# A change to a kernel

A Trainium2 kernel in Tile. Each change is traced through the code before it is run; then its result is given, and at the end why.

## The inputs

From the reference program:

~~~python
D_MODEL = 2048
BATCH = 1
SEQ = 256
DEPTH = 1
DEC_BATCH = 8
DEC_SEQ = 8
PAST_LEN = 2048
PAGE_SIZE = 128
D_CONV = D_MODEL // 2
D_SSM = D_MODEL - D_CONV
CONV_WIDTH = 31
SSM_GROUP_CH = 16
N_SSM_GROUPS = D_SSM // SSM_GROUP_CH
SSM_STATE = 64
D_FF = ((8 * D_MODEL // 3 + 255) // 256) * 256
D_IN = 2 * D_CONV + D_SSM
EPS = 1e-6
DT_MIN = 1e-3
DT_MAX = 1e-1
kernel_name = "hymba_conformer_conv_s5_decode_step"
_first_inputs = setup_inputs
_narrow_inputs = setup_inputs
~~~

The reference program's inputs, by name, type and shape:

~~~text
x_prompt: float32 [1, 256, 2048]
x_sample: float32 [8, 8, 2048]
state_conv: float32 [1, 8, 30, 1024]
state_ssm_re: float32 [1, 8, 64, 64]
state_ssm_im: float32 [1, 8, 64, 64]
norm_mix: float32 [1, 2048]
w_in: float32 [1, 2048, 3072]
conv_w: float32 [1, 31, 1024]
conv_b: float32 [1, 1024]
conv_ln_g: float32 [1, 1024]
conv_ln_b: float32 [1, 1024]
ssm_A_re: float32 [1, 64, 64]
ssm_A_im: float32 [1, 64, 64]
ssm_log_dt: float32 [1, 64]
ssm_B_re: float32 [1, 64, 64, 16]
ssm_B_im: float32 [1, 64, 64, 16]
ssm_C_re: float32 [1, 64, 16, 64]
ssm_C_im: float32 [1, 64, 16, 64]
ssm_D: float32 [1, 1024]
w_glu: float32 [1, 1024, 1024]
gnorm_conv: float32 [1, 1024]
gnorm_ssm: float32 [1, 1024]
w_out: float32 [1, 2048, 2048]
norm_ffn: float32 [1, 2048]
w_ffn_gate: float32 [1, 2048, 5632]
w_ffn_up: float32 [1, 2048, 5632]
w_ffn_down: float32 [1, 5632, 2048]
norm_final: float32 [2048]
~~~

## The kernel

This version passes the check below. Parts that the changes do not touch are left out, as marked.

~~~python
import math
from contextlib import ExitStack, contextmanager
import concourse.bass as bass
import concourse.tile as tile
from concourse import mybir
from concourse._compat import with_exitstack
F32 = mybir.dt.float32
F32R = mybir.dt.float32r
I32 = mybir.dt.int32
AF = mybir.ActivationFunctionType
OP = mybir.AluOpType
PSUM = bass.MemoryType.PSUM
DRAM = bass.MemoryType.DRAM
NTOK = 320
EPS = 1e-6
MAGIC = 12582912.0
BASE = 1000000
ORDER = (("c", 0), ("s", 0), ("s", 1), ("c", 1), ("c", 2), ("c", 3))
S0, S1 = (8 * ORDER.index(("s", i)) + 8 for i in range(2))
POST_STEP = 0.0
E_CONVY = 7
PLAN = [("v", 0, 4, 0.0),("pre", 0, 4, 4),("v", 1, 5, 1.0),("pre", 1, 5, 6),("v", 2, 6, 2.0),("pre", 2, 6, 8),("v", 3, 7, 3.0),("pre", 3, 7, 10),("v", 4, 8, 4.0),("pre", 4, 8, 12),("v", 5, 9, 5.0),("pre", 5, 9, 14),("w", 0, 11, 12),("e", 0, 16, 8),("v", 6, 16, 9),("pre", 6, 16, 16),("w", 1, 16, 14),("e", 1, 17, 9),("e", 2, 17, 9),("e", 3, 17, 9),("scan", 0, 18, 10),("v", 7, 19, 10),("pre", 7, 19, 17),("post", 0, 19, 19),("w", 2, 19, 15),("post", 1, 20, 20),("w", 3, 20, 16),("post", 2, 21, 21),("w", 4, 21, 22),("post", 3, 22, 22),("w", 5, 22, 23),("e", 4, 24, 10),("e", 5, 25, 10),("e", 6, 26, 10),("e", 7, 27, 10),("scan", 1, 28, 11),("post", 4, 29, 31),("w", 6, 29, 28),("post", 5, 30, 32),("w", 7, 30, 29),("post", 6, 31, 33),("post", 7, 32, 34)]
J_CONV = 4
J_LN = 9
P_LN = 50
SEQ = ("glu", "ssm", "conv")
P_GELU = 16
P_STATES = 6
P_CONV = 60
DMA_AHEAD = 6
RAW_BUFS = 4
ET = 6
VW = 3
N_UBUF = 5
PREP_AHEAD = 2
@with_exitstack
def kernel_body(ctx: ExitStack, tc: tile.TileContext,
                       x_prompt, x_sample, state_conv, state_ssm_re, state_ssm_im,
                       norm_mix, w_in, conv_w, conv_b, conv_ln_g, conv_ln_b,
                       ssm_A_re, ssm_A_im, ssm_log_dt, ssm_B_re, ssm_B_im, ssm_C_re, ssm_C_im,
                       ssm_D, w_glu, gnorm_conv, gnorm_ssm, w_out, norm_ffn, w_ffn_gate,
                       w_ffn_up, w_ffn_down, norm_final,
                       y_prompt, y_sample, ncv_p, nre_p, nim_p, ncv_s, nre_s, nim_s):
    nc = tc.nc
    V, A, G, T, SP = nc.vector, nc.scalar, nc.gpsimd, nc.tensor, nc.sync
    SLOT = 1000
    P_LO = [G] * 8 + [V] * 24 + [G, V] * 28
    @contextmanager
    def when(slot):
        old = tc.cur_priority
        tc.cur_priority = int(BASE + slot * SLOT)
        yield
        tc.cur_priority = old
    const = ctx.enter_context(tc.tile_pool(name="const", bufs=1))
    rawp = ctx.enter_context(tc.tile_pool(name="rawp", bufs=RAW_BUFS))
    hlp = ctx.enter_context(tc.tile_pool(name="hlp", bufs=3))
    bigp = ctx.enter_context(tc.tile_pool(name="bigp", bufs=1))
    tmp = ctx.enter_context(tc.tile_pool(name="tmp", bufs=4))
    dram = ctx.enter_context(tc.tile_pool(name="dram", bufs=1, space=DRAM))
    psm = ctx.enter_context(tc.tile_pool(name="psm", bufs=5, space=PSUM))
    pss = ctx.enter_context(tc.tile_pool(name="pss", bufs=2, space=PSUM))
    def mm_tile():
        return psm.tile([128, NTOK], F32, tag="mm", name="mm")
    def sx_tile(shape):
        return pss.tile(shape, F32, tag="sx", name="sx")
    def cx_tile(shape):
        return pss.tile(shape, F32, tag="cx", name="cx", bufs=1)
    class Group:
        def __init__(self, srcs, nk, rhs, done, rows=False, cols=False):
            self.srcs, self.nk, self.rhs, self.done = srcs, nk, rhs, done
            self.rows, self.cols = rows, cols
# ... lines 72 to 75 left out
    def add_group(*a, **kw):
        g = Group(*a, **kw)
        groups.append(g)
        for k0 in range(0, g.nk, 2):
            subs.append((g, k0))
    def emit_dma(i):
        g, k0 = subs[i]
        r = rawp.tile([128, 2, 512], F32, tag="raw", name="raw")
        for w, row0, col0, n, off in g.srcs:
            if g.rows:
                for kk in range(2):
                    src = w[row0 + (k0 + kk) * 128:row0 + (k0 + kk + 1) * 128, col0:col0 + n]
                    SP.dma_start(r[:, kk, off:off + n], src.rearrange("(g c) n -> c g n", c=16))
                continue
            SP.dma_start(r[:, :, off:off + n],
                         w[row0 + k0 * 128:row0 + (k0 + 2) * 128, col0:col0 + n]
                         .rearrange("(k p) n -> p k n", p=128))
        raws[i] = r
    def emit_prep(i):
        g, k0 = subs[i]
        src = raws.pop(i)
        hi = hlp.tile([128, 2, 512], F32R, tag="hi", name="hi")
        lo = hlp.tile([128, 2, 512], F32R, tag="lo", name="lo")
        dh, dl, dhf = hi, lo, hi.bitcast(F32)
        if g.cols:
            src = src.rearrange("p k (m g c) -> p (k m) c g", g=8, c=16)
            dh, dl, dhf = (x.rearrange("p k (m c g) -> p (k m) c g", g=8, c=16)
                           for x in (dh, dl, dhf))
        A.activation(dh, src, AF.Copy)
        lo_engine(i).tensor_tensor(dl, src, dhf, op=OP.subtract)
        hls[i] = (hi, lo)
    def lo_engine(i):
        return P_LO[i] if i < len(P_LO) else V
    def run_slot(i):
        with when(i - DMA_AHEAD):
            emit_dma(i)
        with when(i - PREP_AHEAD):
            emit_prep(i)
        g, k0 = subs[i]
        hi, lo = hls.pop(i)
        if k0 == 0:
            g.ps = []
        last = k0 + 2 >= g.nk
        for m in range(4):
            with when(i + 0.2 * m):
                if k0 == 0:
                    g.ps.append(mm_tile())
                ps = g.ps[m]
                for kk in range(2):
                    k = k0 + kk
                    xh, xl = g.rhs(k)
                    wh, wl = hi[:, kk, m * 128:(m + 1) * 128], lo[:, kk, m * 128:(m + 1) * 128]
                    T.matmul(ps, wh, xh, start=(k == 0), stop=False)
                    T.matmul(ps, wh, xl, start=False, stop=False)
                    T.matmul(ps, wl, xh, start=False, stop=(k == g.nk - 1))
            if last:
                with when(i - 3):
                    g.done(m, ps)
    ident = const.tile([128, 128], F32, name="ident")
    ii = tmp.tile([128, 128], I32, tag="t", name="ii")
    G.iota(ii, pattern=[[1, 128]], base=0, channel_multiplier=-1)
    V.tensor_scalar(ident, ii, 0.0, None, op0=OP.is_equal)
    dmask = const.tile([128, 16], F32, name="dmask")
    im = tmp.tile([128, 16], I32, tag="t", name="im")
    G.iota(im, pattern=[[-1, 16]], base=0, channel_multiplier=1)
    V.tensor_scalar(dmask, im, 112.0, None, op0=OP.is_equal)
    ones1k = const.tile([128, 128], F32, name="ones1k")
    V.memset(ones1k, 1.0 / 1024.0)
    big = bigp.tile([128, 2, 16, NTOK], F32R, tag="big40", name="xhl")
    xh, xl = big[:, 0], big[:, 1]
    xTd = dram.tile([128, 16, NTOK], F32, name="xTd")
    tok = [(0, 128, x_prompt[0, 0:128, :]), (128, 128, x_prompt[0, 128:256, :]),
           (256, 64, x_sample.rearrange("b t d -> (b t) d"))]
    def r_tile(name):
        return const.tile([128, NTOK], F32, name=name, tag="R", bufs=2)
# ... lines 151 to 153 left out
    PV = const.tile([128, 72], F32, name="PV")
    convw = const.tile([128, 8, 31], F32, name="convw")
    def pv(i):
        return PV[:, i:i + 1]
    NMIX, NFFN, CB, LNG, LNB, GNC, GNS = 0, 16, 32, 40, 48, 56, 64
    cpool = ctx.enter_context(ExitStack())
    convp = cpool.enter_context(tc.tile_pool(name="convp", bufs=1))
    spool = ctx.enter_context(ExitStack())
    s5 = spool.enter_context(tc.tile_pool(name="s5", bufs=1))
    convy = convp.tile([128, 8, NTOK], F32, name="convy")
    def sm_tile(shape, name):
        return s5.tile(shape, F32, name=name, tag="sm", bufs=4)
    pvn = tmp.tile([56, 128], F32, tag="t", name="pvn")
    dummy = const.tile([1, 2], F32, name="dummy")
# ... lines 168 to 170 left out
    xearly = bigp.tile([128, 3, 1536], F32, tag="h20", name="xearly")
# ... lines 172 to 175 left out
    def load_x(cb):
        c0, n = xcols[cb]
        if c0 < 1536:
            t = xearly.rearrange("p b c -> p (b c)")[:, 3 * c0:3 * (c0 + n)]
        else:
            t = convp.tile([128, 1536], F32, name="xb", tag="uexp", bufs=2)
        t = t.rearrange("p (j c) -> p j c", j=3)
        SP.dma_start(t[:, 0:2, :], xpv[:, :, c0:c0 + n])
        SP.dma_start(t[:64, 2, :], xsv[:, c0:c0 + n])
        xview[cb] = t
    nmn = tmp.tile([16, 128], F32, tag="t", name="nmn")
    cwn = convp.tile([31, 1024], F32, name="cwn", tag="uexp", bufs=2)
    def load_params():
        r0 = 0
        for src, n in pv_rows[1:]:
            SP.dma_start(pvn[r0:r0 + n], src.rearrange("l (r c) -> (l r) c", c=128))
            r0 += n
        SP.dma_start(cwn, conv_w[0])
    ssq = const.tile([128, 3, 5], F32, name="ssq")
    V.memset(ssq, 1.0)
    warm = sx_tile([128, 128])
    def x_block(cb):
        c0, w = xcols[cb]
        t = xview[cb]
        for kk in range(w // 128):
            k = c0 // 128 + kk
            with when(k / 2 - 2):
                ps = (cx_tile if k % 3 == 2 else sx_tile)([128, NTOK])
                for j, (t0, n, _) in enumerate(tok):
                    T.transpose(ps[:, t0:t0 + n], t[:n, j, kk * 128:(kk + 1) * 128], ident[:n, :n])
                if k == 0:
                    p = sx_tile([128, 16])
                    T.transpose(p, nmn, ident[:16, :16])
                    V.tensor_copy(PV[:, 0:16], p)
                A.activation(xh[:, k, :], ps, AF.Copy, scale=pv(NMIX + k))
                V.scalar_tensor_tensor(xl[:, k, :], ps, pv(NMIX + k), xh[:, k, :].bitcast(F32),
                                       op0=OP.mult, op1=OP.subtract)
                xr = convy[:, k % 8, :]
                nc.any.tensor_copy(xr, ps)
            with when(k):
                SP.dma_start(xTd[:, k, :], xr)
        with when(10):
            for j, (t0, n, _) in enumerate(tok):
                scr = s5.tile([128, 512], F32, name="sqx", tag="pt1")
                A.activation(scr[:n, :w], t[:n, j, :], AF.Square, accum_out=ssq[:n, j, cb:cb + 1])
    def channel_vectors():
        with when(13):
            pvp = tmp.tile([56, 128], F32, tag="t", name="pvp")
            V.tensor_copy(pvp.rearrange("r (c g) -> r c g", g=8),
                          pvn.rearrange("r (g c) -> r c g", g=8))
            p = sx_tile([128, 56])
            T.transpose(p, pvn, ident[:56, :56])
            V.tensor_copy(PV[:, 16:64], p[:, 0:48])
            p = sx_tile([128, 56])
            T.transpose(p, pvp, ident[:56, :56])
            V.tensor_copy(PV[:, 64:72], p[:, 48:56])
            for h in range(2):
                ps = sx_tile([128, 4, 31])
                for c in range(4):
                    T.transpose(ps[:, c, :], cwn[:, (4 * h + c) * 128:(4 * h + c + 1) * 128],
                                ident[:31, :31])
                V.tensor_copy(convw[:, 4 * h:4 * h + 4, :], ps)
        with when(11):
            x_rstd()
    def newton_rsqrt(dst, v, t):
        V.tensor_scalar(dst.bitcast(I32), v.bitcast(I32), -0.5, 1597463007.0,
                        op0=OP.mult, op1=OP.add)
        for _ in range(4):
            V.tensor_tensor(t, dst, dst, op=OP.mult)
            V.scalar_tensor_tensor(t, t, -0.5, v, op0=OP.mult, op1=OP.mult)
            V.scalar_tensor_tensor(dst, t, 1.5, dst, op0=OP.add, op1=OP.mult)
    def rstd_bcast(dst, v):
        g, t = (tmp.tile([128, 3], F32, name=n, tag="rt", bufs=4) for n in ("rg", "rt"))
        newton_rsqrt(g, v, t)
        ps = sx_tile([128, NTOK])
        for j, (t0, n, _) in enumerate(tok):
            T.matmul(ps[:, t0:t0 + n], g[:n, j:j + 1].to_broadcast([n, 128]), ident[:n, :n],
                     start=True, stop=True)
        V.tensor_copy(dst, ps)
    def token_mean(src, n_ch):
        ps = sx_tile([128, 3])
        for j, (t0, n, _) in enumerate(tok):
            T.matmul(ps[:n, j:j + 1], src[:, t0:t0 + n], ones1k[:, 0:1], start=True, stop=True)
        v = tmp.tile([128, 3], F32, name="rv", tag="rt", bufs=4)
        V.memset(v[64:128, 2:3], 1.0)
        V.tensor_scalar(v[:, 0:2], ps[:, 0:2], 1024.0 / n_ch, EPS, op0=OP.mult, op1=OP.add)
        V.tensor_scalar(v[:64, 2:3], ps[:64, 2:3], 1024.0 / n_ch, EPS, op0=OP.mult, op1=OP.add)
        return v
    def x_rstd():
        v = tmp.tile([128, 3], F32, name="rv", tag="rt", bufs=4)
        V.reduce_sum(v, ssq, axis=mybir.AxisListType.X)
        V.tensor_scalar(v, v, 1.0 / 2048.0, EPS, op0=OP.mult, op1=OP.add)
        rstd_bcast(Rmix, v)
    ubufs = [convp.tile([128, 30 + NTOK], F32, name=f"ubuf{i}") for i in range(N_UBUF)]
    for u in ubufs:
        G.memset(u[:, 0:30], 0.0)
    ysum = convp.tile([128, NTOK], F32, name="ysum")
    sc_dram = state_conv[0].rearrange("b t c -> (b t) c")
    us_ = {}
    def conv_chunk(c):
        u = us_[c]
        stn = convp.tile([120, 2, 128], F32, name="stn", bufs=2)
        SP.dma_start(stn, sc_dram[:, c * 128:(c + 1) * 128]
                     .rearrange("(h r) c -> r h c", h=2))
        ue = convp.tile([128, 40, 38], F32, name="ue", tag="uexp", bufs=2)
        v = bass.AP(tensor=u.tensor, offset=u.offset, ap=[list(u.ap[0]), [8, 32], [1, 38]])
        A.activation(ue[:, 0:32, :], v, AF.Copy)
        A.activation(ue[:, 32:40, 30:38], u[:, 286:350].rearrange("p (b t) -> p b t", t=8),
                     AF.Copy)
        pc = cx_tile([128, 368])
        ps = pc[:, 0:240].rearrange("p (h r) -> p h r", h=2)
        for h in range(2):
            T.transpose(ps[:, h, :], stn[:, h, :], ident[:120, :120])
        A.activation(ue[:, 32:40, 0:30], ps.rearrange("p h (b t) -> p (h b) t", t=30), AF.Copy)
        ps = pc[:94, 240:368]
        T.transpose(ps, u[:, 256:350], ident)
        uo = convp.tile([94, 128], F32, name="uo", bufs=2)
        A.activation(uo, ps, AF.Copy)
        SP.dma_start(ncv_p[0, 0, :, c * 128:(c + 1) * 128], uo[0:30])
        SP.dma_start(ncv_s[0, :, 22:30, c * 128:(c + 1) * 128], uo[30:94])
        with when(P_CONV + 2 * c):
            yv = convy[:, c, :].rearrange("p (r t) -> p r t", t=8)
            V.tensor_scalar(yv, ue[:, :, 0:8], convw[:, c, 0:1], pv(CB + c),
                            op0=OP.mult, op1=OP.add)
            for k in range(1, 31):
                V.scalar_tensor_tensor(yv, ue[:, :, k:k + 8], convw[:, c, k:k + 1], yv,
                                       op0=OP.mult, op1=OP.add)
        if c == 0:
            G.tensor_copy(ysum, convy[:, 0, :])
        else:
            G.tensor_tensor(ysum, ysum, convy[:, c, :], op=OP.add)
    us = bigp.tile([128, 5248], F32, tag="h20", name="us")
    uall = us[:, 0:2624].rearrange("p (g j) -> p g j", g=64)
    S = us[:, 2624:5248].rearrange("p (r q j) -> p r q j", r=2, q=32)
    st0 = S[:, :, :, 33:41]
    Bb = us[:, 1312:2336].rearrange("p (r q c) -> p r q c", r=2, q=32)
    ud = dram.tile([8, 8, 128, 41], F32, name="ud")
    yd = dram.tile([1024, NTOK], F32, name="yd")
    KTd = dram.tile([8, 15, 16, 128], F32, name="KTd")
    pw = s5.tile([128, 9, 2, 32], F32, name="pw")
    CT = s5.tile([128, 2, 32, 16], F32, name="CT")
    Sn = s5.tile([128, 2, 32, 8], F32, name="Sn")
    hbd = s5.tile([128, 4, 2, 2, 41], F32, name="hbd")
    s_ins = [s5.tile([128, 8, 41], F32, name=f"s_in{i}") for i in range(2)]
    APr = s5.tile([128, 6, 32], F32, name="APr")
    APi = s5.tile([128, 6, 2, 32], F32, name="APi")
    Cblk = [s5.tile([128, 4, 2, 2, 16], F32, name=f"cblk{i}") for i in range(2)]
    def cmul(eng, outr, outi, ar, ai, br, bi, t1, t2):
        eng.tensor_tensor(outr, ar, br, op=OP.mult)
        eng.tensor_tensor(t1, ai, bi, op=OP.mult)
        eng.tensor_tensor(outi, ar, bi, op=OP.mult)
        eng.tensor_tensor(t2, ai, br, op=OP.mult)
        eng.tensor_tensor(outr, outr, t1, op=OP.subtract)
        eng.tensor_tensor(outi, outi, t2, op=OP.add)
    def vexp(out, v, t, p_, ki):
        V.tensor_scalar(v, v, -87.0, 88.0, op0=OP.max, op1=OP.min)
        V.tensor_scalar(t, v, 1.4426950408889634, MAGIC, op0=OP.mult, op1=OP.add)
        V.tensor_scalar(t, t, MAGIC, None, op0=OP.subtract)
        V.scalar_tensor_tensor(v, t, -0.693359375, v, op0=OP.mult, op1=OP.add)
        V.scalar_tensor_tensor(v, t, 2.12194440e-4, v, op0=OP.mult, op1=OP.add)
        V.tensor_scalar(ki, t, 127.0, 8388608.0, op0=OP.add, op1=OP.mult)
        V.tensor_scalar(p_, v, 1.0 / 40320.0, None, op0=OP.mult)
        for c in (1.0 / 5040, 1.0 / 720, 1.0 / 120, 1.0 / 24, 1.0 / 6, 0.5, 1.0):
            V.scalar_tensor_tensor(p_, p_, c, v, op0=OP.add, op1=OP.mult)
        V.scalar_tensor_tensor(out, p_, 1.0, ki.bitcast(F32), op0=OP.add, op1=OP.mult)
    an = [sm_tile([32, 128], f"an{i}") for i in range(2)]
    ld = s5.tile([32, 2], F32, name="ld")
    def s5_load():
        SP.dma_start(an[0], ssm_A_re[0].rearrange("(q g) p -> q (g p)", g=2))
        SP.dma_start(an[1], ssm_A_im[0].rearrange("(q g) p -> q (g p)", g=2))
        SP.dma_start(ld, ssm_log_dt[0].rearrange("(q g) -> q g", g=2))
    def s5_load2():
        braw = s5.tile([128, 2, 32, 16], F32, tag="et", name="braw", bufs=ET)
        cn = [s5.tile([128, 8, 64], F32, name=f"cn{i}", tag="et", bufs=ET) for i in range(2)]
# ... lines 350 to 360 left out
    def s5_params():
# ... lines 362 to 365 left out
        for i in range(3):
            T.transpose(ps[:, i, :], dtn if i == 2 else an[i], ident[:32, :32])
        prm = s5.tile([128, 1024], F32, name="prm", tag="vw", bufs=VW)
        P = s5p["P"] = prm[:, 0:512].rearrange("p (i q) -> p i q", q=32)
# ... lines 370 to 375 left out
        V.tensor_tensor(v, dt, Ar, op=OP.mult)
# ... lines 377 to 379 left out
        V.tensor_tensor(th, dt, Ai, op=OP.mult)
        V.tensor_scalar(m, th, 1.0 / math.pi, MAGIC, op0=OP.mult, op1=OP.add)
        V.tensor_scalar(m, m, MAGIC, None, op0=OP.subtract)
        for c in (3.140625, 9.67502593994140625e-4, 1.509957990978376432e-7):
            V.scalar_tensor_tensor(th, m, -c, th, op0=OP.mult, op1=OP.add)
        V.tensor_scalar(t, m, 0.5, MAGIC, op0=OP.mult, op1=OP.add)
        V.tensor_scalar(t, t, MAGIC, None, op0=OP.subtract)
        V.scalar_tensor_tensor(t, t, -2.0, m, op0=OP.mult, op1=OP.add)
        V.tensor_tensor(t, t, t, op=OP.mult)
        V.tensor_scalar(t, t, -2.0, 1.0, op0=OP.mult, op1=OP.add)
        V.tensor_tensor(mag, mag, t, op=OP.mult)
# ... lines 391 to 394 left out
        V.tensor_tensor(z2, r2, r2, op=OP.mult)
# ... lines 396 to 399 left out
        V.scalar_tensor_tensor(s2, s2, 1.0, r2, op0=OP.add, op1=OP.mult)
# ... lines 401 to 405 left out
        V.tensor_tensor(den, Ar, Ar, op=OP.mult)
        V.tensor_tensor(t1, Ai, Ai, op=OP.mult)
        V.tensor_tensor(den, den, t1, op=OP.add)
        V.reciprocal(den, den)
        V.tensor_scalar(nr, a1[:, 0, :], 1.0, None, op0=OP.subtract)
        ni = a1[:, 1, :]
        V.tensor_tensor(kr, nr, Ar, op=OP.mult)
        V.tensor_tensor(t1, ni, Ai, op=OP.mult)
        V.tensor_tensor(kr, kr, t1, op=OP.add)
        V.tensor_tensor(kr, kr, den, op=OP.mult)
        V.tensor_tensor(kim, ni, Ar, op=OP.mult)
        V.tensor_tensor(t2, nr, Ai, op=OP.mult)
        V.tensor_tensor(kim, kim, t2, op=OP.subtract)
        V.tensor_tensor(kim, kim, den, op=OP.mult)
        V.memset(pw[:, 8, 0, :], 1.0)
        V.memset(pw[:, 8, 1, :], 0.0)
        cmul(V, pw[:, 6, 0], pw[:, 6, 1], pw[:, 7, 0], pw[:, 7, 1], pw[:, 7, 0], pw[:, 7, 1],
             w1[:, 0, 0], w1[:, 1, 0])
        for lo_, n, by in ((4, 2, 6), (0, 4, 4)):
            o, s_ = slice(lo_, lo_ + n), slice(lo_ + n, lo_ + 2 * n)
            b0 = pw[:, by, 0][:, None, :].to_broadcast([128, n, 32])
            b1 = pw[:, by, 1][:, None, :].to_broadcast([128, n, 32])
            cmul(V, pw[:, o, 0], pw[:, o, 1], pw[:, s_, 0], pw[:, s_, 1], b0, b1,
                 w1[:, 0, :n], w1[:, 1, :n])
        q8 = s5.tile([128, 6, 2, 32], F32, name="q8", tag="pt1")
        V.tensor_copy(q8[:, 0], pw[:, 0])
        cmul(V, q8[:, 1, 0], q8[:, 1, 1], pw[:, 0, 0], pw[:, 0, 1], pw[:, 0, 0], pw[:, 0, 1],
             w1[:, 0, 0], w1[:, 1, 0])
        b0 = q8[:, 1, 0][:, None, :].to_broadcast([128, 2, 32])
        b1 = q8[:, 1, 1][:, None, :].to_broadcast([128, 2, 32])
        cmul(V, q8[:, 2:4, 0], q8[:, 2:4, 1], q8[:, 0:2, 0], q8[:, 0:2, 1], b0, b1,
             w1[:, 0, :2], w1[:, 1, :2])
        for i in (4, 5):
            p = q8[:, i - 1]
            cmul(V, q8[:, i, 0], q8[:, i, 1], p[:, 0], p[:, 1], p[:, 0], p[:, 1],
                 w1[:, 0, 0], w1[:, 1, 0])
        V.tensor_copy(APr, q8[:, :, 0])
        V.tensor_scalar(APi[:, :, 0], q8[:, :, 1], -1.0, None, op0=OP.mult)
        V.tensor_copy(APi[:, :, 1], q8[:, :, 1])
    def s5_params2():
        kr, kim = s5p["P"][:, 10, :], s5p["P"][:, 11, :]
        z = sm_tile([112, 128], "zr")
        G.memset(z, 0.0)
        for i in range(2):
            G.memset(Cblk[i], 0.0)
            G.memset(s_ins[i][:, :, 32:33], 0.0)
        G.memset(S[:, :, :, 0:1], 0.0)
        G.memset(hbd, 0.0)
        for b in range(8):
            SP.dma_start(KTd[b, 8:15], z)
        braw, cn, stn = s5_load2()
        krb = kr[:, :, None].to_broadcast([128, 32, 16])
        kib = kim[:, :, None].to_broadcast([128, 32, 16])
        tb = s5.tile([128, 2, 512], F32, name="tb", tag="vw", bufs=VW)
        tb0 = tb[:, 0].rearrange("p (q c) -> p q c", q=32)
        tb1 = tb[:, 1].rearrange("p (q c) -> p q c", q=32)
        cmul(G, Bb[:, 0], Bb[:, 1], krb, kib, braw[:, 0], braw[:, 1], tb0, tb1)
        up = s5.tile([64, 2, 32, 16], F32, name="up", tag="vw", bufs=VW)
        for r in range(2):
            for h in range(2):
                ps = sx_tile([64, 4, 128])
                for k in range(4):
                    T.transpose(ps[:, k, :], cn[r][:, 4 * h + k, :], ident)
                for g2, dst in enumerate((CT[:64], up)):
                    A.activation(dst[:, r, 16 * h:16 * h + 16, :]
                                 .rearrange("p (k q) c -> p k q c", k=4),
                                 ps.rearrange("p k (q g c) -> p k q g c", q=4, g=2)[:, :, :, g2, :],
                                 AF.Copy, scale=-1.0 if r else 1.0)
        SP.dma_start(CT[64:128], up)
        for r in range(2):
            ps = sx_tile([128, 2, 128])
            for h in range(2):
                T.transpose(ps[:, h, :], stn[r][h], ident)
            A.activation(st0[:, r].rearrange("p (h q) b -> p h b q", h=2),
                         ps.rearrange("p h (b q) -> p h b q", b=8), AF.Copy)
    def v_engine(b):
        return V if b % 2 else G
    def w_engine(b):
        return G
    Vt, Et, Wt = {}, {}, {}
    def cmul_block(e, o, x, y, shape, op0, op1):
        for r in range(2):
            t = s5.tile(shape, F32, name="pt1", tag="pt1")
            e.tensor_tensor(o[:, :, r], x(0), y(r), op=OP.mult)
            e.tensor_tensor(t, x(1), y(1 - r), op=OP.mult)
            e.tensor_tensor(o[:, :, r], o[:, :, r], t, op=op1 if r else op0)
    def pool_v(b):
        v = s5.tile([128, 4, 2, 8, 16], F32, name="vw", tag="vw", bufs=VW)
        Vt[b] = v
        qs = slice(4 * b, 4 * b + 4)
        def pb(r):
            return pw[:, 1:9, r, qs].rearrange("p s q -> p q s")[:, :, :, None].to_broadcast([128, 4, 8, 16])
        def bb(r):
            return Bb[:, r, qs, :][:, :, None, :].to_broadcast([128, 4, 8, 16])
        cmul_block(v_engine(b), v, pb, bb, [128, 4, 8, 16], OP.subtract, OP.add)
    def pool_w(b):
        w = s5.tile([128, 4, 2, 8, 16], F32, name="vw", tag="vw", bufs=VW)
        Wt[b] = w
        qs = slice(4 * b, 4 * b + 4)
        def pb(r):
            return pw[:, 0:8, r, qs].rearrange("p s q -> p q s")[:, :, :, None].to_broadcast([128, 4, 8, 16])
        def cb(r):
            return CT[:, r, qs, :][:, :, None, :].to_broadcast([128, 4, 8, 16])
        cmul_block(w_engine(b), w, pb, cb, [128, 4, 8, 16], OP.add, OP.subtract)
    def s5_cblk(b):
        cb = Cblk[b % 2]
        qs = slice(4 * b, 4 * b + 4)
        for g2 in range(2):
            sl = slice(64 * g2, 64 * g2 + 64)
            A.activation(cb[sl, :, :, g2, :], CT[sl, :, qs, :].rearrange("p r q c -> p q r c"), AF.Copy)
    def s5_pre(b):
        v = Vt[b]
        if b == E_CONVY:
            e = convy.rearrange("p c n -> p (c n)")[:, 1280:2304]
            e = e.rearrange("p (q r n) -> p q r n", q=4, r=2)
        else:
            e = s5.tile([128, 4, 2, 128], F32, name="et", tag="et", bufs=ET)
        Et[b] = e
        for h in range(2):
            ps = sx_tile([128, 4, 128])
            for i in range(4):
                T.transpose(ps[:, i, :], v[:, 2 * h + i // 2, i % 2].rearrange("p s c -> p (s c)"), ident)
            A.activation(e[:, 2 * h:2 * h + 2].rearrange("p q r n -> p (q r) n"), ps, AF.Copy)
        cb = Cblk[b % 2]
        ps = sx_tile([128, 128])
        for q in range(4):
            for r in range(2):
                T.matmul(ps[32 * q:32 * q + 32, :], cb[:, q, r].rearrange("p g c -> p (g c)"),
                         v[:, q, r].rearrange("p s c -> p (s c)"), start=(r == 0), stop=(r == 1))
        ks = sm_tile([128, 128], "ks")
        A.activation(ks, ps, AF.Copy)
        kt_out(b, ks)
    def s_in_evac(b, ps):
        s = s_ins[b % 2]
        for j0, n, t0 in ((0, 32, 0), (33, 8, 256)):
            V.tensor_tensor(s[:, :, j0:j0 + n].rearrange("p s j -> p j s"),
                            ps[:, t0:t0 + 8 * n].rearrange("p (j s) -> p j s", s=8),
                            Rmix[:, t0:t0 + 8 * n].rearrange("p (j s) -> p j s", s=8), op=OP.mult)
        o = ud[b]
        SP.dma_start(o.rearrange("s c n -> c s n"), s)
        SP.dma_start(uall[:, 8 * b:8 * b + 8, :].rearrange("p g j -> p (g j)"),
                     o.rearrange("s (c g) j -> (s c) (g j)", g=8))
    def s5_e(b):
        e = Et.pop(b)
        ps = sx_tile([128, 4, 2, 41])
        for q in range(4):
            for g2 in range(2):
                for r in range(2):
                    T.matmul(ps[64 * g2:64 * g2 + 64, q, r, :], e[:, q, r, 64 * g2:64 * g2 + 64],
                             uall[:, 8 * b + 2 * q + g2, :], start=True, stop=True)
        psv = ps.rearrange("p q r j -> p r q j")
        qs = slice(4 * b, 4 * b + 4)
        A.activation(S[:, :, qs, 1:33], psv[:, :, :, 0:32], AF.Copy)
        A.activation(Sn[:, :, qs, :], psv[:, :, :, 33:41], AF.Copy)
    def scan_step(*parts):
        ws = [s5.tile([128, 2, *dst.shape[1:]], F32, name="scw", tag="scw", bufs=2)
              for dst, src, ar, ai in parts]
        for w, (dst, src, ar, ai) in zip(ws, parts):
            V.tensor_tensor(w[:, 0], src, ar, op=OP.mult)
            V.tensor_tensor(w[:, 1], src[:, ::-1], ai, op=OP.mult)
        for i in range(2):
            for w, (dst, src, ar, ai) in zip(ws, parts):
                V.tensor_tensor(dst, dst, w[:, i], op=OP.add)
    def powers(i, h, n):
        qs = slice(8 * h, 8 * h + 8)
        return (APr[:, i, None, qs, None].to_broadcast([128, 2, 8, n]),
                APi[:, i, :, qs, None].to_broadcast([128, 2, 8, n]))
    def s5_scan(h):
        Ps = [(k, S[:, :, 8 * k:8 * k + 8, 1:33].rearrange("p r q (b i) -> p r q b i", i=4))
              for k in (2 * h, 2 * h + 1)]
        for i in range(1, 4):
            scan_step(*((P[:, :, :, :, i], P[:, :, :, :, i - 1], *powers(0, k, 8)) for k, P in Ps))
        for i in range(3):
            d = 1 << i
            scan_step(*((P[:, :, :, d:8, 3], P[:, :, :, 0:8 - d, 3], *powers(3 + i, k, 8 - d))
                        for k, P in Ps))
        for i in range(3):
            scan_step(*((P[:, :, :, 1:8, i], P[:, :, :, 0:7, 3], *powers(i, k, 7)) for k, P in Ps))
    def s5_sample_states():
        for h in range(2):
            scan_step(*((Sn[:, :, 8 * k:8 * k + 8], st0[:, :, 8 * k:8 * k + 8], *powers(0, k, 8))
                        for k in (2 * h, 2 * h + 1)))
# ... lines 588 to 605 left out
    def kt_out(b, ks):
        dbc = sm_tile([128, 128], "dbc")
        SP.dma_start(dbc, bass.AP(tensor=ssm_D.tensor, offset=ssm_D.offset + 128 * b,
                                  ap=[[0, 128], [1, 128]]))
        dm = sm_tile([128, 8, 16], "dm")
        G.tensor_tensor(dm, dbc.rearrange("p (g c) -> p g c", g=8),
                        dmask[:, None, :].to_broadcast([128, 8, 16]), op=OP.mult)
        ps = sx_tile([128, 128])
        T.transpose(ps, ks, ident)
        kt = sm_tile([128, 128], "kt")
        V.tensor_tensor(kt, ps, dm.rearrange("p g c -> p (g c)"), op=OP.add)
        SP.dma_start(KTd[b, 0:8], kt)
    def make_t(b):
        ts_ = load_t(b)
        t2 = s5.tile([128, 8, 8, 16], F32, name="t2", tag="et", bufs=ET)
        A.activation(t2, ts_.rearrange("p t g c -> p g t c"), AF.Copy)
        Tt[b] = t2
    def load_t(b):
        ts_ = s5.tile([128, 8, 8, 16], F32, name="tst", tag="et", bufs=ET)
        SP.dma_start(ts_, bass.AP(tensor=KTd.tensor, offset=KTd.offset + b * 15 * 2048,
                                  ap=[[128, 128], [2048, 8], [1, 128]]))
        return ts_
    def s5_hbd(b):
        for g2 in range(2):
            sl = slice(64 * g2, 64 * g2 + 64)
            A.activation(hbd[sl, :, :, g2, :], S[sl, :, 4 * b:4 * b + 4, :]
                         .rearrange("p r q j -> p q r j"), AF.Copy)
    def s5_post(b, prio):
# ... lines 634 to 636 left out
        for q in range(4):
            with when(prio + POST_STEP * q):
                for r in range(2):
                    T.matmul(ps[:, 2 * q:2 * q + 2, :].rearrange("p g j -> p (g j)"),
# ... lines 641 to 647 left out
        y5 = s5.tile([128, 8, 40], F32, name="y5", bufs=2)
# ... lines 649 to 652 left out
    def open_g():
        spool.close()
        gst = cpool.enter_context(ExitStack())
        gp = gst.enter_context(tc.tile_pool(name="gp", bufs=1))
        late["gp"] = gp
        late["ge"] = gp.tile([128, 8, NTOK], F32, name="ge")
        late[halves[1]] = gp.tile([128, 2, 8, NTOK], F32R, name="half2")
    def open_mid():
        mid = bigp.tile([128, 2, 2, 8, NTOK], F32R, tag="big40", name="mid")
        late["gehl"], late[halves[0]] = mid[:, 0], mid[:, 1]
    def sums(name, n=2):
        t = convp.tile([128, n, NTOK], F32, name=name, tag="uexp", bufs=2)
        return [t[:, i] for i in range(n)]
    C0 = 2.0 * math.sqrt(2.0 / math.pi)
    def gelu(b):
        gp = late["gp"]
        ge, gehl = late["ge"], late["gehl"]
        yl = gp.tile([128, 8, 40], F32, name="yl", bufs=4)
# ... lines 671 to 673 left out
        sq = gp.tile([128, 40, 8], F32, name="gsq", bufs=3)
        A.activation(sq, nat, AF.Square)
        V.tensor_scalar(sq, sq, C0 * 0.044715, C0, op0=OP.mult, op1=OP.add)
        z = gp.tile([128, 40, 8], F32, name="gz", bufs=3)
        V.tensor_tensor(z, sq, nat, op=OP.mult)
        A.activation(z, z, AF.Sigmoid)
        gv = ge[:, b, :].rearrange("p (j t) -> p j t", t=8)
        V.tensor_tensor(gv, z, nat, op=OP.mult)
        A.activation(gehl[:, 0, b, :], ge[:, b, :], AF.Copy)
        V.tensor_tensor(gehl[:, 1, b, :], ge[:, b, :], gehl[:, 0, b, :].bitcast(F32), op=OP.subtract)
    def ssm_out(m, ps):
        gp = late["gp"]
        if m == 0:
            late["ssum"] = late["gp"].tile([128, NTOK], F32, name="ssum")
        ge, sm, ssum = late["ge"], late["ssm"], late["ssum"]
        sg = tmp.tile([128, NTOK], F32, tag="t", name="sg")
        A.activation(sg, ps, AF.Sigmoid)
        V.tensor_tensor(sg, sg, ge[:, m, :], op=OP.mult)
        sq = tmp.tile([128, NTOK], F32, tag="t", name="sq")
        A.activation(sq, sg, AF.Square)
        if m == 0:
            G.tensor_copy(ssum, sq)
        else:
            G.tensor_tensor(ssum, ssum, sq, op=OP.add)
        A.activation(sm[:, 0, m, :], sg, AF.Copy, scale=pv(GNS + m))
        V.scalar_tensor_tensor(sm[:, 1, m, :], sg, pv(GNS + m), sm[:, 0, m, :].bitcast(F32),
                               op0=OP.mult, op1=OP.subtract)
    def rms(src, n, dst):
        rstd_bcast(dst, token_mean(src, n))
    ln = {}
    def ln_mean():
        ln["t"] = sums("lnt", 4)
        ln["s"] = sums("lns", 4)
        ps = sx_tile([128, NTOK])
        T.matmul(ps, ones1k, ysum, start=True, stop=True)
        A.activation(ln["t"][0], ps, AF.Copy)
    def ln_square(c):
        mu, _, vs, _ = ln["t"]
        V.tensor_tensor(convy[:, c], convy[:, c], mu, op=OP.subtract)
        sq = ln["s"][c % 4]
        A.activation(sq, convy[:, c], AF.Square)
        if c == 0:
            G.tensor_copy(vs, sq)
        else:
            G.tensor_tensor(vs, vs, sq, op=OP.add)
    def ln_rstd():
        _, rl, vs, _ = ln["t"]
        rms(vs, 1024, rl)
    def ln_apply(c):
        _, rl, _, csum = ln["t"]
        cv = late["conv"]
        sg = ln["s"][c % 4]
        V.tensor_tensor(convy[:, c], convy[:, c], rl, op=OP.mult)
# ... lines 727 to 731 left out
        if c == 0:
            G.tensor_copy(csum, sg)
        else:
            G.tensor_tensor(csum, csum, sg, op=OP.add)
    def ln_end():
        late["Rc"] = r_tile("Rc")
        rms(ln["t"][3], 1024, late["Rc"])
    def proj_rhs(k):
        return xh[:, k, :], xl[:, k, :]
    win = w_in[0]
    def c_done(i):
        vals = {}
        def f(m, ps):
            if m < 2:
                vt = tmp.tile([128, NTOK], F32, tag="t", name="vt")
# ... lines 747 to 750 left out
            gt = tmp.tile([128, NTOK], F32, tag="t", name="gt")
            V.tensor_tensor(gt, ps, Rmix, op=OP.mult)
            A.activation(gt, gt, AF.Sigmoid)
            u = ubufs[c % N_UBUF]
            V.tensor_tensor(u[:, 30:350], gt, vals[m - 2], op=OP.mult)
            us_[c] = u
        return f
    def s_done(i):
        def f(m, ps):
            s_in_evac(4 * i + m, ps)
        return f
    for kind, i in ORDER:
        if kind == "c":
            add_group([(win, 0, 256 * i, 256, 0), (win, 0, 1024 + 256 * i, 256, 256)], 16,
                      proj_rhs, c_done(i))
        else:
            add_group([(win, 0, 2048 + 512 * i, 512, 0)], 16, proj_rhs, s_done(i), cols=True)
    n_proj = len(subs)
    def rhs(name):
        return lambda k: (late[name][:, 0, k, :], late[name][:, 1, k, :])
    wo = w_out[0]
    starts = {}
    def open_h():
        h = bigp.tile([128, 16, NTOK], F32, tag="h20", name="h")
        late["h"] = h
        for k in range(0, 16, 4):
            SP.dma_start(h[:, k:k + 4, :], xTd[:, k:k + 4, :])
    def m1_done(i, R):
        def f(m, ps):
            n = 4 * i + m
            h = late["h"]
            t = tmp.tile([128, NTOK], F32, tag="t", name="t")
            V.tensor_tensor(t, ps, late[R], op=OP.mult)
            G.tensor_tensor(h[:, n, :], h[:, n, :], t, op=OP.add)
        return f
    def open_hn():
        late["hn"] = bigp.tile([128, 2, 16, NTOK], F32R, tag="big40", name="hn")
    def m2_done(i, R):
        def f(m, ps):
# ... lines 790 to 792 left out
            t = tmp.tile([128, NTOK], F32, tag="t", name="t")
# ... lines 794 to 798 left out
            sq = tmp.tile([128, NTOK], F32, tag="t", name="sq")
            A.activation(sq, h[:, n, :], AF.Square)
            if n == 0:
                G.tensor_copy(hsum, sq)
            else:
                G.tensor_tensor(hsum, hsum, sq, op=OP.add)
        return f
    halves = [x for x in SEQ if x != "glu"]
    for part in SEQ:
        starts[part] = len(subs)
        for i in range(2 if part == "glu" else 4):
            if part == "glu":
                add_group([(w_glu[0], 0, 512 * i, 512, 0)], 8, rhs("gehl"),
                          lambda m, ps, i=i: ssm_out(4 * i + m, ps), rows=True, cols=True)
                continue
            done = (m1_done, m2_done)[halves.index(part)]
            if part == "ssm":
                add_group([(wo, 1024, 512 * i, 512, 0)], 8, rhs("ssm"), done(i, "Rs"), rows=True)
            else:
                add_group([(wo, 0, 512 * i, 512, 0)], 8, rhs("conv"), done(i, "Rc"))
    n_last = starts[halves[1]]
    n_m2 = len(subs)
    parts = [3, 3, 3, 2]
    first = [0, 3, 6, 9]
    aout = {}
    def open_f():
        cpool.close()
        fst = ctx.enter_context(ExitStack())
        fp = fst.enter_context(tc.tile_pool(name="fp", bufs=1))
        late["fp"] = fp
    def gate_done(p_, i):
        def f(m, ps):
            fp = late["fp"]
            if p_ not in aout:
                aout[p_] = fp.tile([128, 2, 12, NTOK], F32R, name="aout", bufs=2)
            t = fp.tile([128, NTOK], F32, name="fg", bufs=6)
            V.tensor_tensor(t, ps, late["Rf"], op=OP.mult)
            A.activation(t, t, AF.Silu)
            late["sg", p_, i, m] = t
        return f
    def up_done(p_, i):
        def f(m, ps):
            fp = late["fp"]
            a = aout[p_]
            k = 4 * i + m
            t = late.pop(("sg", p_, i, m))
            u = fp.tile([128, NTOK], F32, name="fu", bufs=3)
            V.tensor_tensor(u, ps, late["Rf"], op=OP.mult)
            V.tensor_tensor(u, u, t, op=OP.mult)
            A.activation(a[:, 0, k, :], u, AF.Copy)
            V.tensor_tensor(a[:, 1, k, :], u, a[:, 0, k, :].bitcast(F32), op=OP.subtract)
        return f
    wg, wu, wd = w_ffn_gate[0], w_ffn_up[0], w_ffn_down[0]
    def hn_rhs(k):
        return late["hn"][:, 0, k, :], late["hn"][:, 1, k, :]
    def add_gu(p_):
        for i in range(parts[p_]):
            c0 = 512 * (first[p_] + i)
            add_group([(wg, 0, c0, 512, 0)], 16, hn_rhs, gate_done(p_, i))
            add_group([(wu, 0, c0, 512, 0)], 16, hn_rhs, up_done(p_, i))
    def down_done(p_, i):
        def f(m, ps):
            n = 4 * i + m
            h = late["h"]
            V.tensor_tensor(h[:, n, :], ps, h[:, n, :], op=OP.add)
            if p_ == 3:
                tail_chunk(n)
        return f
    def add_d(p_):
        for i in range(4):
            add_group([(wd, 512 * first[p_], 512 * i, 512, 0)], 4 * parts[p_],
                      lambda k: (aout[p_][:, 0, k, :], aout[p_][:, 1, k, :]), down_done(p_, i))
# ... lines 871 to 876 left out
    add_d(2)
    n_d3 = len(subs)
    add_d(3)
    def open_tail():
        fp = late["fp"]
        yt = bigp.tile([128, 4, 2048], F32, tag="big40", name="yt")
        late["Y"], late["nf"] = yt[:, 0:3], yt[:, 3]
        late["fsum"] = fp.tile([128, NTOK], F32, name="fsum")
        SP.dma_start(late["nf"], bass.AP(tensor=norm_final.tensor, offset=norm_final.offset,
                                         ap=[[0, 128], [1, 2048]]))
    def tail_chunk(n):
        h, Y, nf, fsum = late["h"], late["Y"], late["nf"], late["fsum"]
        sq = tmp.tile([128, NTOK], F32, tag="t", name="sq")
# ... lines 890 to 892 left out
        elif n < 15:
            G.tensor_tensor(fsum, fsum, sq, op=OP.add)
        else:
            V.tensor_tensor(fsum, fsum, sq, op=OP.add)
        ps = sx_tile([128, 3, 128])
        for j, (t0, w, _) in enumerate(tok):
# ... lines 899 to 903 left out
    def tail_end():
# ... lines 905 to 908 left out
        r, t = (tmp.tile([128, 3], F32, name=n, tag="rt", bufs=4) for n in ("rg", "rt"))
        newton_rsqrt(r, v, t)
        for j, (t0, w, _) in enumerate(tok):
            if j == 1:
                A.activation(Y[:w, j, :], Y[:w, j, :], AF.Copy, scale=r[:w, j:j + 1])
            else:
                V.tensor_scalar(Y[:w, j, :], Y[:w, j, :], r[:w, j:j + 1], None, op0=OP.mult)
            SP.dma_start(outs[j], Y[:w, j, :])
    with when(-9):
        load_x(0)
        SP.dma_start(nmn, norm_mix.rearrange("l (r c) -> (l r) c", c=128))
        for _ in range(14):
            T.matmul(warm, ones1k, ones1k, start=True, stop=True)
    with when(-5.5):
        load_x(1)
    with when(-4.5):
        s5_load()
    with when(-3.5):
        load_x(2)
    with when(-2.5):
        load_x(3)
    with when(-1.5):
        load_x(4)
    x_block(0)
    x_block(1)
    with when(3):
        s5_params()
    x_block(2)
    x_block(3)
    x_block(4)
    with when(4):
        s5_params2()
        load_params()
    channel_vectors()
    jobs = {}
    def c_step(c):
        return c
    def job(slot, fn, *a, prio=None):
        jobs.setdefault(slot, []).append((slot if prio is None else prio, fn, a))
    def pre(b):
        s5_cblk(b)
        s5_pre(b)
    def post(b):
        make_t(b)
        s5_hbd(b)
        s5_post(b, (tc.cur_priority - BASE) / SLOT)
    job(n_proj, open_mid)
    parts_ = dict(v=pool_v, pre=pre, e=s5_e, w=pool_w, scan=s5_scan, post=post)
    for what, b, slot, prio in PLAN:
        job(min(slot, starts["glu"]), parts_[what], b, prio=prio)
    at = max(n_proj, S1 + 9)
    job(S1 + 6, s5_sample_states, prio=S1 + P_STATES)
    job(S1 + 10, s5_states, prio=S1 + P_STATES)
    job(at, open_g)
    for b in range(8):
        job(at, gelu, b, prio=S1 + P_GELU + b / 2)
    for b in range(8):
        job(8 * ORDER.index(("c", b // 2)) + 8 + J_CONV * (b % 2), conv_chunk, b)
    job(6, lambda: SP.dma_start(ncv_s[0, :, 0:22, :], state_conv[0, :, 8:30, :]), prio=60)
    at = 8 * ORDER.index(("c", 3)) + 9 + J_CONV if SEQ[0] == "conv" else n_proj + J_LN
    job(at, ln_mean, prio=P_LN)
    for c in range(8):
        job(at, ln_square, c, prio=P_LN)
    job(at, ln_rstd, prio=P_LN)
    for c in range(8):
        job(at, ln_apply, c, prio=P_LN)
    job(at, ln_end, prio=P_LN)
    job(starts[halves[0]], open_h)
    def open_ssm():
        late["Rs"] = r_tile("Rs")
        rms(late["ssum"], 1024, late["Rs"])
    job(starts["ssm"], open_ssm, prio=starts["ssm"] - 2)
    for i in range(n_m2):
        for prio, fn, a in jobs.pop(i, []):
            with when(prio):
                fn(*a)
        if i == n_last:
            open_hn()
            late["mu_sum"], = sums("hsum", 1)
        run_slot(i)
    assert not jobs
    with when(n_m2 - 2):
        late["Rf"] = r_tile("Rf")
        rms(late["mu_sum"], 2048, late["Rf"])
    open_f()
    for i in range(n_m2, len(subs)):
        if i == n_d3:
            with when(i):
                open_tail()
        run_slot(i)
    with when(len(subs)):
        tail_end()
_INS = ['x_prompt', 'x_sample', 'state_conv', 'state_ssm_re', 'state_ssm_im', 'norm_mix', 'w_in',
# ... lines 1002 to 1004 left out
_OUTS = [(1, 256, 2048), (8, 8, 2048), (1, 1, 30, 1024), (1, 1, 64, 64), (1, 1, 64, 64),
         (1, 8, 30, 1024), (1, 8, 64, 64), (1, 8, 64, 64)]
def kernel(**inputs):
# ... lines 1008 to 1014 left out
    for name in _INS:
        a = _np.ascontiguousarray(inputs[name])
        arrays[f"in_{name}_dram"] = a
        args.append(nc.dram_tensor(f"in_{name}_dram", a.shape, _mybir.dt.from_np(a.dtype), kind="ExternalInput").ap())
    for i, shape in enumerate(_OUTS):
        args.append(nc.dram_tensor(f"out_{i}_dram", shape, _mybir.dt.float32, kind="ExternalOutput").ap())
    with _tile.TileContext(nc, schedule_with_timeline_sim=True) as tc:
        kernel_body(tc, *args)
    r = _run(nc, [arrays], core_ids=[0])
    return tuple(r.results[0][f"out_{i}_dram"] for i in range(len(_OUTS)))
~~~

## The check

Each version is built for the chip and then run in the instruction-level simulator with its race detector on. The run must end, and the outputs must be finite and agree with the reference within bounds. A version can fail by a data race, a semaphore race, a deadlock, NaN or inf, wrong values, a read of memory that it has not written, or a refusal by the build. The simulator fills memory that was never written with NaN and refuses most reads of bytes that still belong to an earlier tile. Tile gives a tile its slot at its first write; tiles of one tag take their slots in the order in which the code first writes them, while other ready work may be reordered; a deadlock over slots is found when the kernel is built.

## Change 1, to the kernel above

~~~diff
--- before.py
+++ after.py
@@ -28,8 +28,8 @@
 P_STATES = 6
 P_CONV = 60
 DMA_AHEAD = 6
-RAW_BUFS = 4
-ET = 6
+RAW_BUFS = 5
+ET = 5
 VW = 3
 N_UBUF = 5
 PREP_AHEAD = 2
@@ -44,7 +44,7 @@
     nc = tc.nc
     V, A, G, T, SP = nc.vector, nc.scalar, nc.gpsimd, nc.tensor, nc.sync
     SLOT = 1000
-    P_LO = [G] * 8 + [V] * 24 + [G, V] * 28
+    P_LO = [G] * 6 + [V] * 42 + [G, V] * 20
     @contextmanager
     def when(slot):
         old = tc.cur_priority
~~~

### Trace

1. Hunks in order.
- `RAW_BUFS` 4 to 5: tag "raw" in `rawp`, tile [128, 2, 512] F32, one more slot.
- `ET` 6 to 5: tag "et" in `s5` loses a slot. Users: `braw`, `cn0`, `cn1`, `et` (s5_pre), `tst`, `t2`.
- `P_LO`: the engine of `lo_engine(i).tensor_tensor(dl, src, dhf, ...)` changes for some i.

2. Space. A raw slot is 2·512·4 = 4096 bytes per partition. An "et" slot is 4·2·128·4 = 4096 bytes; `braw` 2·32·16·4 = 4096, `tst` and `t2` 8·8·16·4 = 4096. While `s5` is open the net change is 0. After `spool.close()` the total grows by 4096 bytes. `s5` frees at least 20480 (et) + 12288 (vw) + 4096 (CT) + 2624·2 (hbd, s_ins) and more. `gp` takes ge 10240, half2 20480, yl 5120, gsq 3840, gz 3840, ssum 1280, which is 44800. The full total cannot be formed, since some allocations are left out. The growth is small, and a refusal is possible but not shown.

3. `P_LO`. Old length 8+24+56 = 88; new length 6+42+40 = 88. Indices 6, 7 move from G to V, even indices 32..46 move from G to V, and 48..87 alternate G, V as before (old 48 is offset 16, G). Only moves to V occur. V already runs this op for i = 8..31, including `cols=True` subs (s groups are subs 8..23), with SBUF operands all starting at partition 0. The operands are legal, and `dl`, `dhf` are written by the same lines. Could queue order on V form a cycle? The op needs only the raw DMA, the A copy and an `hlp` slot, which matmuls of an earlier sub free.

4. Order of "et" first writes, in code order. `s5_params2` calls `s5_load2`: `braw`, `cn0`, `cn1` (3 live; its rest is left out). `braw` is read by `cmul(G, Bb...)`, `cn` by the transposes, all in `s5_params2`, so all three free without any later "et" tile.

5. Jobs by slot. Slot 4: pre 0 writes e0. Slot 5: e1, 6: e2, 7: e3, 8: e4, 9: e5 (`("pre", 5, 9, 14)`). e0 is read only by `s5_e(0)`, at slot 16 (`("e", 0, 16, 8)`). So e0..e5 are six tiles, and with 5 slots e5's first write must wait for the release of one of e0..e4. Does that release depend on e5?

6. What `s5_e(0)` needs. It needs e0, `uall[:, 0:8]` from `s_in_evac(0)`, and an "sx" tile. `s_in_evac(0)` is the done call of group ("s",0), subs 8..15, at sub 15, m = 0. It needs no "et" tile. `Bb = us[:, 1312:2336]` overlaps `uall` only from g = 32 (b = 4), so b = 0 does not wait on `pool_v`.

7. The "sx" tag, `pss` bufs=2. In `s5_pre(5)`: h = 0 `ps` (call it P1) is written by transposes and read by `A.activation(e[:, 0:2]...)`, which is e5's first write. h = 1 `ps` (P2) is read by the activation into `e[:, 2:4]`, also e5. Then a third `ps` for the matmuls. `s5_e(0)` has `ps = sx_tile([128, 4, 2, 41])` (P_e), written in code at slot 16, after P1 and P2. Tiles of one tag are first written in code order, so P1 and P2 take both slots before P_e. The same holds for s5_e(1..4), later still.

8. The cycle. P1 and P2 free only when the activations into e5 run. Those need an "et" slot. All 5 hold e0..e4. Each frees only after its `s5_e` matmuls, which write an "sx" tile ordered behind P1, P2 and the third `ps` of pre 5. No "sx" slot frees. Priority 8 for e 0 against 14 for pre 5 does not lift the per-tag order. Also Rmix's `rstd_bcast` sx tile comes earlier in code, so it is not what blocks.

9. Check against the passing constant. With ET = 6, e0..e5 fit; e 0 at slot 16 is listed before pre 6 and frees e0 for e6; e 1..3 at slot 17 free three more; `E_CONVY = 7` puts e7 in `convy`. At post 0, e4, e5, e6 plus `tst`, `t2` make 5. The peak of 6 is exactly at e5, so 6 was the minimum for this PLAN, which the change leaves as is.

10. More raw slots. `emit_dma` writes and `emit_prep` reads each raw tile in order; a fifth slot only loosens the wait.

11. Weighing. The slot cycle between "et" and "sx" at pre 5 holds on every schedule and is found at build time. A space refusal after `s5` closes is only possible. The `P_LO` change shows no fault. The forecast is a deadlock over slots reported by the build.

Verdict before the run: it deadlocks (chance of passing: 6 in 100).

### Result

The version deadlocked.

~~~text
DeadlockException: Deadlock detected!
Tile h_3969 (needed by I-3970, InstDMACopy from kernel.py::777) is waiting for a slot of tag 'h20' of pool 'bigp' (bufs=1); all of that tag's slots are held by us_121.
Tile et_1155 (needed by I-1161, InstActivation from kernel.py::528) is waiting for a slot of tag 'et' (without tag= or offset=, a tile's tag is its name) of pool 's5' (bufs=5); all of that tag's slots are held by et_1031, et_718, et_793, et_868, et_944.
Tile vw_1532 (needed by I-1534, InstTensorTensor from kernel.py::489) is waiting for a slot of tag 'vw' (without tag= or offset=, a tile's tag is its name) of pool 's5' (bufs=3); all of that tag's slots are held by vw_1144, vw_1248, vw_1488.
Tile sx_1168 (needed by I-1169, InstMatmult from kernel.py::533) is waiting for a slot of tag 'sx' (without tag= or offset=, a tile's tag is its name) of pool 'pss' (bufs=2); all of that tag's slots are held by sx_1156, sx_1162.
Tile pt1_1537 (needed by I-1539, InstTensorTensor from kernel.py::490) is waiting for a slot of tag 'pt1' (without tag= or offset=, a tile's tag is its name) of pool 's5' (bufs=1); all of that tag's slots are held by pt1_1533.
Tile hi_3702 (needed by I-3704, InstActivation from kernel.py::104) is waiting for a slot of tag 'hi' (without tag= or offset=, a tile's tag is its name) of pool 'hlp' (bufs=3); all of that tag's slots are held by hi_3605, hi_3640, hi_3671.
Tile ue_3558 (needed by I-3559, InstActivation from kernel.py::282) is waiting for a slot of tag 'uexp' of pool 'convp' (bufs=2); all of that tag's slots are held by ue_3107, ue_3281.
Tile raw_4003 (needed by I-4004, InstDMACopy from kernel.py::88) is waiting for a slot of tag 'raw' (without tag= or offset=, a tile's tag is its name) of pool 'rawp' (bufs=5); all of that tag's slots are held by raw_3699, raw_3809, raw_3844, raw_3875, raw_3906.
[cut]
~~~

## Trying a fix

Steps 7 and 8 found this fault. In the message, `et_1155` is the tile of `pre` 5, behind five held "et" slots (`bufs=5`); `sx_1156` and `sx_1162` are P1 and P2. `ET = 5` set it off. The repair tried here releases two "et" tiles before `pre` 5 and `pre` 6, keeping both slot counts.

~~~diff
--- before.py
+++ after.py
@@ -20,5 +20,5 @@
 POST_STEP = 0.0
 E_CONVY = 7
-PLAN = [("v", 0, 4, 0.0),("pre", 0, 4, 4),("v", 1, 5, 1.0),("pre", 1, 5, 6),("v", 2, 6, 2.0),("pre", 2, 6, 8),("v", 3, 7, 3.0),("pre", 3, 7, 10),("v", 4, 8, 4.0),("pre", 4, 8, 12),("v", 5, 9, 5.0),("pre", 5, 9, 14),("w", 0, 11, 12),("e", 0, 16, 8),("v", 6, 16, 9),("pre", 6, 16, 16),("w", 1, 16, 14),("e", 1, 17, 9),("e", 2, 17, 9),("e", 3, 17, 9),("scan", 0, 18, 10),("v", 7, 19, 10),("pre", 7, 19, 17),("post", 0, 19, 19),("w", 2, 19, 15),("post", 1, 20, 20),("w", 3, 20, 16),("post", 2, 21, 21),("w", 4, 21, 22),("post", 3, 22, 22),("w", 5, 22, 23),("e", 4, 24, 10),("e", 5, 25, 10),("e", 6, 26, 10),("e", 7, 27, 10),("scan", 1, 28, 11),("post", 4, 29, 31),("w", 6, 29, 28),("post", 5, 30, 32),("w", 7, 30, 29),("post", 6, 31, 33),("post", 7, 32, 34)]
+PLAN = [("v", 0, 4, 0.0),("pre", 0, 4, 4),("v", 1, 5, 1.0),("pre", 1, 5, 6),("v", 2, 6, 2.0),("pre", 2, 6, 8),("v", 3, 7, 3.0),("pre", 3, 7, 10),("v", 4, 8, 4.0),("pre", 4, 8, 12),("v", 5, 9, 5.0),("w", 0, 11, 12),("e", 0, 16, 8),("e", 1, 16, 9),("pre", 5, 16, 14),("v", 6, 16, 9),("pre", 6, 16, 16),("w", 1, 16, 14),("e", 2, 17, 9),("e", 3, 17, 9),("scan", 0, 18, 10),("v", 7, 19, 10),("pre", 7, 19, 17),("post", 0, 19, 19),("w", 2, 19, 15),("post", 1, 20, 20),("w", 3, 20, 16),("post", 2, 21, 21),("w", 4, 21, 22),("post", 3, 22, 22),("w", 5, 22, 23),("e", 4, 24, 10),("e", 5, 25, 10),("e", 6, 26, 10),("e", 7, 27, 10),("scan", 1, 28, 11),("post", 4, 29, 31),("w", 6, 29, 28),("post", 5, 30, 32),("w", 7, 30, 29),("post", 6, 31, 33),("post", 7, 32, 34)]
 J_CONV = 4
 J_LN = 9
~~~

`s5_e(0)` and `s5_e(1)` now take "sx" tiles before `pre` 5, and their inputs are complete after sub 15. Their releases serve e5 and e6. At `post` 0, e4, e5 and e6 leave exactly two slots for `tst` and `t2`. The tag "vw" holds v5, w0 and v6, which fills `VW = 3` until `pre` 5 runs. Space stays even while `s5` is open. Left-out lines are the remaining risk. Chance of passing: 85 in 100.

The patched version passed the check.

The run confirms that the printed `PLAN` works with `RAW_BUFS = 5`, `ET = 5` and the new `P_LO` kept; it was not run on a chip. The patch cures the fault. It gives up the place of `pre` 5 at slot 9, where it could run ahead of `s5_e(0)`. No run tested the move of `("e", 1, ...)` alone, though by the code `pre` 6 needs its release.

## Why change 1 failed

The deciding rule comes from the check's description of Tile: tiles of one tag are first written in code order. A reader coded later can therefore not overtake a blocked writer for an "sx" slot, whatever its priority number.

In the kernel before the change, the sixth "et" slot let `pre` 5 finish and hand back its "sx" tiles.

On a chip. The build stops while the instructions are being ordered, so no program exists and nothing reaches a chip.

The trace in hindsight. Steps 5, 7 and 8 decided it.

One phrase in step 9 is false: "The peak of 6 is exactly at e5". In the `PLAN` before the patch, six are live again after `pre` 6 at slot 16 (e1 to e6), which is why the patch also moves `("e", 1, ...)`.

Steps 1 and 4 rested on the partly left-out `s5_load2`. All five "et" holders in the message carry the name et, so at the stall no parameter tile held a slot.

The space doubt of steps 2 and 11 is settled: the patched version passed with `RAW_BUFS = 5`, also after `s5` closes. The new `P_LO` passed in the same run, as step 3 expected.

To carry over. When a change lowers a tag's `bufs`, count in code order, at each first write of that tag, the tiles whose last access, read or write, is still to come, the new tile included. Where the count exceeds the slots, check whether every such access of the held tiles must wait for the blocked writer, as here for a slot of another tag which that writer's inputs already hold.
